# A change to a kernel

A Trainium2 kernel in Tile for eight cores. Each change is traced through the code before it is run; then its result is given, and at the end why.

## The inputs

From the reference program:

~~~python
D_MODEL = 2048
BATCH = 1
SEQ = 256
DEPTH = 2
DEC_BATCH = 1
DEC_SEQ = 512
PAST_LEN = 128
HEAD_DIM = 64
N_HEADS_TOTAL = D_MODEL // HEAD_DIM
H_C = N_HEADS_TOTAL // 4
H_A = (N_HEADS_TOTAL - H_C) // 2
H_B = N_HEADS_TOTAL - H_C - H_A
KV_A = H_A // 4
KV_B = H_B // 4
KV_C = H_C // 4
C_PATTERNS = ((128, 1), (512, 4), (2048, 16))
N_C_GROUPS = len(C_PATTERNS)
D_MIX = (H_A + H_B + H_C) * HEAD_DIM
BLOCK = 128
WIN_A = 128
GRID_W = 64
ROPE_THETA = 10000.0
T5_BUCKETS = 32
T5_MAX_DISTANCE = 1024
N_BIAS_HEADS = H_A + N_C_GROUPS * H_C
RMS_EPS = 1e-6
NEG_INF = -1e30
SPLIT_SIZES = (
    H_A * HEAD_DIM, KV_A * HEAD_DIM, KV_A * HEAD_DIM, H_A * HEAD_DIM,
    H_B * HEAD_DIM, KV_B * HEAD_DIM, KV_B * HEAD_DIM, H_B * HEAD_DIM,
    N_C_GROUPS * H_C * HEAD_DIM, N_C_GROUPS * KV_C * HEAD_DIM, N_C_GROUPS * KV_C * HEAD_DIM, H_C * HEAD_DIM,
)
D_IN_PROJ = sum(SPLIT_SIZES)
kernel_name = "hybrid_parallel_group_encoder"
_drawn_inputs = setup_float32
def setup_float32(seed: int = 0) -> dict:
    key = jax.random.key(0)
    ks = jax.random.split(key, 13)
    f32 = jnp.float32
    return {
        "x_prompt": jax.random.normal(ks[0], (BATCH, SEQ, D_MODEL), f32),
        "x_sample": jax.random.normal(ks[1], (DEC_BATCH, DEC_SEQ, D_MODEL), f32),
        "ln_g": 1.0 + 0.05 * jax.random.normal(ks[2], (DEPTH, D_MODEL), f32),
        "w_in": jax.random.normal(ks[3], (DEPTH, D_MODEL, D_IN_PROJ), f32) * D_MODEL ** -0.5,
        "q_norm_a": 1.0 + 0.05 * jax.random.normal(ks[4], (DEPTH, HEAD_DIM), f32),
        "k_norm_a": 1.0 + 0.05 * jax.random.normal(ks[5], (DEPTH, HEAD_DIM), f32),
        "sink_a": 0.5 * jax.random.normal(ks[6], (DEPTH, H_A), f32),
        "q_norm_b": 1.0 + 0.05 * jax.random.normal(ks[7], (DEPTH, HEAD_DIM), f32),
        "k_norm_b": 1.0 + 0.05 * jax.random.normal(ks[8], (DEPTH, HEAD_DIM), f32),
        "q_norm_c": 1.0 + 0.05 * jax.random.normal(ks[9], (DEPTH, HEAD_DIM), f32),
        "k_norm_c": 1.0 + 0.05 * jax.random.normal(ks[10], (DEPTH, HEAD_DIM), f32),
        "rel_bias": 0.1 * jax.random.normal(ks[11], (T5_BUCKETS, N_BIAS_HEADS), f32),
        "w_out": jax.random.normal(ks[12], (DEPTH, D_MIX, D_MODEL), f32) * D_MIX ** -0.5,
    }
def setup_float32(seed=0):
    import zlib
    import numpy as np
    out = dict(_drawn_inputs(seed))
    spreads = {}
    factors = {'ln_g': 6.004,
     'q_norm_a': 8.0,
     'k_norm_a': 8.0,
     'sink_a': 8.0,
     'q_norm_b': 8.0,
     'k_norm_b': 8.0,
     'q_norm_c': 8.0,
     'k_norm_c': 8.0,
     'rel_bias': 8.0}
    for name, (base, spread) in spreads.items():
        noise = np.random.default_rng([zlib.crc32(name.encode()), seed]).standard_normal(out[name].shape)
        drawn = base * np.exp(spread * noise) if base else spread * noise
        out[name] = jnp.asarray(drawn.astype(out[name].dtype))
    for name, factor in factors.items():
        out[name] = (out[name] * factor).astype(out[name].dtype)
    return out
def setup_inputs():
    return {k: jnp.asarray(v).astype(jnp.bfloat16) for k, v in setup_float32(0).items()}
~~~

## The kernel

This version passes the check below. Parts that the changes do not touch are left out, as marked.

~~~python
import contextlib
import math
import numpy as np
import ml_dtypes
import concourse.bass as bass
from concourse import mybir
dt = mybir.dt
ALU = mybir.AluOpType
ACTF = mybir.ActivationFunctionType
AX = mybir.AxisListType
F32, F32R, F16, BF = dt.float32, dt.float32r, dt.float16, dt.bfloat16
ALL = [list(range(8))]
EPS = 1e-6
NEG = -1e30
TOK = 768
NCH = 16
S_U2 = 1.0 / 64.0
# ... lines 18 to 22 left out
def _bucket(rel):
    half, me = 16, 8
    n = np.abs(rel)
    lr = np.log(np.maximum(n, 1).astype(np.float32) / np.float32(me)).astype(np.float32)
    lr = lr / np.float32(math.log(1024 / me))
    large = np.minimum(me + (lr * np.float32(half - me)).astype(np.int32), half - 1)
    return np.where(rel > 0, half, 0) + np.where(n < me, n, large)
def _onehot(lines):
    out = np.zeros((33, len(lines) * 256), np.float32)
    for i, (d, ok) in enumerate(lines):
# ... lines 33 to 39 left out
def _consts():
# ... lines 41 to 55 left out
    cos = np.ones((2, 128, TOK), np.float32)
    sin = np.zeros((2, 128, TOK), np.float32)
    for p in range(64):
        pos = row if p < 32 else col
        ang = (pos * inv[p % 16]).astype(np.float32)
        s = np.sin(ang) * (-1.0 if p % 32 < 16 else 1.0)
        for ty, off in ((1, 0), (1, 64)):
            cos[ty, off + p] = np.cos(ang)
            sin[ty, off + p] = s
    c["cos"], c["sin"] = cos, sin
    fl = np.zeros((8, 128, 8), np.float32)
    for pid in range(8):
        a = 1.0 if pid < 4 else 0.0
        j = pid // 2
        fl[pid, :, 0] = a
        fl[pid, :, 1] = 1 - a
        fl[pid, :, 2] = NEG * (1 - a)
        fl[pid, :, 3] = 1.0 if j == 0 else 0.0
        fl[pid, :, 4] = 1.0 if j == 1 else 0.0
        fl[pid, :, 5] = 1.0 if j >= 2 else 0.0
        fl[pid, :, 6] = NEG * a
    c["flags"] = fl
# ... lines 78 to 81 left out
    c["bones"] = bo
    return c
def kernel(tc, ins, outs):
    nc = tc.nc
    pid = nc.partition_id()
    def within(e, lo, hi_):
        return nc.s_assert_within(e, lo, hi_, skip_runtime_bounds_check_because="pid is in range(8)")
    hi = pid // 4
    rem = within(pid - hi * 4, 0, 3)
    jj = within(pid // 2 - hi * 2, 0, 1)
    cj = pid // 6
    half = within(pid - (pid // 2) * 2, 0, 1)
    ab_base = hi * 1920
    cst = {k: nc.inline_tensor(v, name="cst_" + k) for k, v in _consts().items()}
    cst = {k: (v.ap() if hasattr(v, "ap") and callable(v.ap) else v) for k, v in cst.items()}
    SB = tc.tile_pool(name="sb", bufs=1)
    UP = tc.tile_pool(name="up", bufs=1)
    ST = tc.tile_pool(name="st", bufs=1)
    WK = tc.tile_pool(name="wk", bufs=2)
    PB = tc.tile_pool(name="pb", bufs=2, space=bass.MemoryType.PSUM)
    PX = tc.tile_pool(name="px", bufs=4, space=bass.MemoryType.PSUM)
    DR = tc.tile_pool(name="dr", bufs=1, space=bass.MemoryType.DRAM)
    with SB as sb, UP as up, WK as wk, PB as pb, PX as px, DR as dr, contextlib.ExitStack() as es_:
        st = es_.enter_context(ST)
        nc.scalar.preload_act_table_set("natural_log_exp_and_others")
        id32 = sb.tile([128, 128], F32, name="id32", tag="id32")
        nc.sync.dma_start(out=id32[:], in_=cst["ident"][:, :])
        id16 = sb.tile([128, 128], F16, name="id16", tag="id16")
        idb = sb.tile([128, 128], BF, name="idb", tag="idb")
# ... lines 111 to 146 stand in the diff
            koff = 768 + 1920 * jj + 4608 * hi - 1856 * cj
            voff = 960 + 1920 * jj + 4800 * hi - 1856 * cj
            ko = [within(koff + 64 * x + 64 * x * hi, 0, 6592) for x in range(3)]
            vo = [within(voff + 64 * x + 64 * x * hi, 0, 6592) for x in range(3)]
            qo = ab_base + 192 * rem
            qc = [3840 + 512 * g + 64 * pid for g in range(3)]
            pieces = [
                [(0, ko[0], 64), (64, ko[1], 64)],
                [(0, ko[2], 64), (64, vo[2], 64)],
                [(0, vo[0], 64), (64, vo[1], 64)],
                [(0, qo, 64), (64, qc[0], 64)],
                [(0, qo + 64, 64), (64, qc[1], 64)],
                [(0, qo + 128, 64), (64, qc[2], 64)],
                [(0, qo + 1152, 128)],
                [(0, qo + 1280, 64), (64, 6144 + 64 * pid, 64)],
            ]
            wts = []
            for i, pc in enumerate(pieces):
                t = sb.tile([128, NCH, 128], BF, name=f"w{l}_{i}", tag="w", bufs=5)
                for d0, c0, n in pc:
                    nc.sync.dma_start(out=t[:, :, d0:d0 + n], in_=W[:, :, bass.ds(c0, n)])
                wts.append(t)
            wo = sb.tile([128, 8, 2, 256], BF, name=f"wo{l}", tag="wo")
            ab = w_out[l][0:1536, bass.ds(pid * 256, 256)].rearrange("(r s) c -> s r c", s=192)
            cc_ = w_out[l][1536:2048, bass.ds(pid * 256, 256)].rearrange("(r s) c -> s r c", s=64)
            nc.sync.dma_start(out=wo[:, :, 0, :], in_=ab[0:128])
            nc.sync.dma_start(out=wo[0:64, :, 1, :], in_=ab[128:192])
            nc.sync.dma_start(out=wo[64:128, :, 1, :], in_=cc_)
            return wts, wo
        weights = load_w(0)
        bo32 = wk.tile([128, 128], F32, name="bo32", tag="bo32", bufs=1)
        nc.sync.dma_start(out=bo32[:], in_=cst["bones"][:, :])
        bones = sb.tile([128, 128], F32R, name="bones", tag="bones")
        nc.vector.tensor_copy(out=bones[:], in_=bo32[:])
        ones32 = sb.tile([128, 128], F32, name="ones32", tag="ones32")
        nc.vector.memset(ones32[:], 1.0)
        onesr = sb.tile([128, 128], F32R, name="onesr", tag="onesr")
        nc.vector.tensor_copy(out=onesr[:], in_=ones32[:])
        ones_s = sb.tile([128, 128], F32R, name="ones_s", tag="ones_s")
        nc.vector.tensor_scalar(out=ones_s[:], in0=ones32[:], scalar1=1.0 / (16 * 2048), scalar2=None, op0=ALU.mult)
# ... lines 187 to 200 stand in the diff
                nc.gpsimd.dma_start(out=sk[:], in_=ins["sink_a"][l:l + 1, bass.ds(rem * 3, 3)].to_broadcast([128, 3]))
                s2 = sb.tile([128, 3], F32, name=f"sk{l}", tag=f"sk{l}")
                nc.vector.tensor_scalar(out=s2[:], in0=sk[:], scalar1=flags[:, 0:1], scalar2=flags[:, 2:3], op0=ALU.mult, op1=ALU.add)
                sinks.append(s2)
            rbs = sb.tile([33, 6], BF, name="rbs", tag="rbs")
            nc.vector.memset(rbs[:], NEG)
            nc.gpsimd.dma_start(out=rbs[0:32, 0:3], in_=ins["rel_bias"][:, bass.ds(rem * 3, 3)])
# ... lines 208 to 251 stand in the diff
        msb = pb.tile([128, TOK], F32, name="msb", tag="big")
        for b in range(6):
            dg = wk.tile([128, 128], F32, name="dg", tag="dg32", bufs=1)
            nc.vector.tensor_scalar(out=dg[:], in0=id32[:], scalar1=ms[:, b:b + 1], scalar2=1.0 / 2048, op0=ALU.mult, op1=ALU.mult)
            nc.tensor.matmul(msb[:, b * 128:(b + 1) * 128], ones32[:], dg[:], start=True, stop=True)
        eb, rb = stats(msb, 1.0)
        es_.close()
        es_.__enter__()
        late = es_.enter_context(tc.tile_pool(name="late", bufs=1, reuse_waits="tile"))
        TAB, TABP, TG = [], [], []
        def bias_tables():
            rbf = sb.tile([33, 6], BF, name="rbf", tag="rbf")
            nc.vector.tensor_scalar(out=rbf[:, 0:3], in0=rbs[:, 0:3], scalar1=flags[0:33, 0:1], scalar2=None, op0=ALU.mult)
            nc.vector.tensor_copy(out=rbf[:, 3:6], in_=rbs[:, 3:6])
            rrep = sb.tile([33, 6, 128], BF, name="rrep", tag="rrep")
            nc.vector.tensor_copy(out=rrep[:], in_=rbf[:].unsqueeze(2).to_broadcast([33, 6, 128]))
            def skew(d, L, p0, n):
                o = p0 * L + 127
                return d[o:o + n * (L - 1)].rearrange("(p l) -> p l", l=L - 1)
            def build(oh, L, segs, nm):
                lin = wk.tile([128, 1792], BF, name="lin", tag="lin", bufs=1)
                for slot, c0, c1 in segs:
                    for c in range(c0, c1, 512):
                        w_ = min(512, c1 - c)
                        ps = px.tile([128, 512], F32, name="psl", tag="aux")
                        nc.tensor.matmul(ps[:, :w_], rrep[:, slot, :], oh[:, c:c + w_], start=True, stop=True)
                        nc.scalar.copy(out=lin[:, c:c + w_], in_=ps[:, :w_])
                d = dr.tile([128 * L + 256], BF, name=nm, tag=nm)
                nc.sync.dma_start(out=d[0:128 * L].rearrange("(p l) -> p l", l=L), in_=lin[:, 0:L])
                return d
            def main_tables(d, L, i):
                ts = sb.tile([128, 7, 128], BF, name=f"tab{i}", tag=f"tab{i}")
                nc.sync.dma_start(out=ts[:, 0:6, :], in_=skew(d, L, 0, 128)[:, 0:1536].rearrange("p (d j) -> p d j", j=256)[:, :, 0:128])
                nc.sync.dma_start(out=ts[:, 6, :], in_=skew(d, L, 0, 128)[:, 1536:1664])
                tp = sb.tile([128, 6, 64], BF, name=f"tabp{i}", tag=f"tabp{i}")
# ... lines 287 to 291 left out
            oha = wk.tile([33, 1792], BF, name="oha", tag="rr")
            nc.sync.dma_start(out=oha[:], in_=cst["oh_ab"][:, :])
            for i in range(3):
                d = build(oha, 1792, [(i, 0, 1792)], f"sk_ab{i}")
                ts, tp = main_tables(d, 1792, i)
                TAB.append(ts)
                TABP.append(tp)
            ohc = wk.tile([33, 1792], BF, name="ohc", tag="rr")
            nc.sync.dma_start(out=ohc[:], in_=cst["oh_c"][:, 0:1792])
            d = build(ohc, 1792, [(3, 0, 1792)], "sk_c0")
            ts, tp = main_tables(d, 1792, 3)
            TAB.append(ts)
            TABP.append(tp)
            ohd = wk.tile([33, 1536], BF, name="ohd", tag="rr")
            nc.sync.dma_start(out=ohd[:], in_=cst["oh_c"][:, 1792:3328])
            d = build(ohd, 1536, [(4, 0, 768), (5, 768, 1536)], "sk_c1")
            tg = sb.tile([128, 2, 128], BF, name="tg", tag="tg")
            for k in range(2):
                nc.sync.dma_start(out=tg[:, k, :], in_=skew(d, 1536, 0, 128)[:, k * 768 + 256:k * 768 + 384])
            tgp = sb.tile([128, 4, 64], BF, name="tgp", tag="tgp")
            for rl in range(2):
                sp = skew(d, 1536, rl * 64, 64)
                for k in range(2):
                    o = k * 768 + (1 - rl) * 256
                    nc.sync.dma_start(out=tgp[rl * 64:rl * 64 + 64, 2 * k, :], in_=sp[:, o:o + 64])
                    nc.sync.dma_start(out=tgp[rl * 64:rl * 64 + 64, 2 * k + 1, :], in_=sp[:, o + 256:o + 320])
            TG.append((tg, tgp))
# ... lines 319 to 328 stand in the diff
                    nc.tensor.transpose(ps[:, b * 128:(b + 1) * 128], xo[:, b, t * 128:(t + 1) * 128], idb[:])
                nc.vector.tensor_copy(out=xres[:, t, :], in_=ps[:])
        cast_rr = [0]
        def proj(l, wt, u, dyn):
            if l == 0:
                wr = []
                for q in range(4):
                    t = wk.tile([128, 4, 128], F32R, name="wr", tag="wr", bufs=5)
                    eng = (nc.gpsimd, nc.vector)[cast_rr[0] % 2]
                    cast_rr[0] += 1
                    eng.tensor_copy(out=t[:], in_=wt[:, q * 4:q * 4 + 4, :])
                    wr.append(t)
# ... lines 341 to 413 stand in the diff
                n = cc.remote_dma_broadcast_einops(kd[:, 0:128, :], kA[:], remote_sem=sm, repeat="R p c -> S R p c")
                n += cc.remote_dma_broadcast_einops(kd[:, 128:192, :], kB[:], remote_sem=sm, repeat="R p c -> S R p c")
# ... lines 416 to 447 stand in the diff
                    sd, x64 = hi * 2 + 4, (i - 3) * 64
                nc.sync.dma_start(out=dst, in_=kd[bass.ds(sd, 2), bass.ds(x64, 64), :].rearrange("h r t -> r h t"))
                for h_ in range(2):
                    vsrc = vall[:, bass.ds(sd + h_, 1), :].rearrange("p o (b c) -> p (o b) c", c=192)
                    nc.gpsimd.tensor_copy(out=V[:, h_ * 3:h_ * 3 + 3, i, :], in_=vsrc[:, :, bass.ds(x64, 64)])
            if l == 0:
                bias_tables()
                load_res()
            ev = [0]
            def unit(qblks, segs, nkb, vmap, ph, mt, qc0, sink, mix):
                nq = len(qblks)
                s = pb.tile([128, 2, 512], F32, name="s", tag="big")
                sf = s[:].rearrange("p a b -> p (a b)")
                width = max(c0 + n for c0, n, *_ in segs[0])
                for jq in range(nq):
                    for c0, n, i, ks, bias in segs[jq]:
                        p0 = (i // 3) * 64
                        o = sf[:, jq * 512 + c0:jq * 512 + c0 + n]
                        nc.tensor.matmul(o, qt[i % 3][p0:p0 + 64, qblks[jq] * 128:qblks[jq] * 128 + 128], kt[i % 3][p0:p0 + 64, ks:ks + n], start=True, stop=False)
                        nc.tensor.matmul(o, idb[:], bias, start=False, stop=True)
                sv = (lambda jq: s[:, jq, 0:width]) if nq == 2 else (lambda jq: sf[:, 0:width])
                mx = wk.tile([128, 2], F32, name="mx", tag="mx", bufs=4)
                if nq == 2:
                    nc.vector.reduce_max(out=mx[:, 0:2], in_=s[:, :, 0:width], axis=AX.X)
                else:
                    nc.vector.reduce_max(out=mx[:, 0:1], in_=sf[:, 0:width], axis=AX.X)
                nm = wk.tile([128, 2], F32, name="nm", tag="nm", bufs=4)
                if sink is None:
                    nc.vector.tensor_scalar(out=nm[:, :nq], in0=mx[:, :nq], scalar1=-1.0, scalar2=None, op0=ALU.mult)
                else:
                    nc.vector.tensor_scalar(out=nm[:, :nq], in0=mx[:, :nq], scalar1=sink, scalar2=-1.0, op0=ALU.max, op1=ALU.mult)
                p = wk.tile([128, 1024], F16, name="p", tag="p", bufs=2)
                den = wk.tile([128, 2], F32, name="den", tag="den", bufs=4)
                for jq in range(nq):
                    nc.scalar.activation(out=p[:, jq * 512:jq * 512 + width], in_=sv(jq), func=ACTF.Exp, bias=nm[:, jq:jq + 1], accum_out=den[:, jq:jq + 1])
                if sink is not None:
                    es = wk.tile([128, 2], F32, name="es", tag="es", bufs=4)
                    nc.scalar.activation(out=es[:, :nq], in_=nm[:, :nq], func=ACTF.Exp, bias=sink)
                    nc.vector.tensor_tensor(out=den[:, :nq], in0=den[:, :nq], in1=es[:, :nq], op=ALU.add)
                ri = wk.tile([128, 2], F32, name="ri", tag="ri", bufs=4)
                nc.vector.reciprocal(out=ri[:, :nq], in_=den[:, :nq])
                dg = wk.tile([128, 2, 128], F16, name="dgh", tag="dgh", bufs=3)
                for jq in range(nq):
                    nc.vector.tensor_scalar(out=dg[:, jq, :], in0=id16[:], scalar1=ri[:, jq:jq + 1], scalar2=None, op0=ALU.mult)
                Q = nq * 128
                pt = wk.tile([128, 6, 256], F16, name="pt", tag="pt", bufs=2)
                per = 512 // Q
                for k0 in range(0, nkb, per):
                    kn = min(per, nkb - k0)
                    pp = px.tile([128, 512], F32, name="pp", tag="aux")
# ... lines 498 to 500 left out
                    dst = pt[:, k0:k0 + kn, 0:Q]
                    src = pp[:, 0:kn * Q].rearrange("p (k q) -> p k q", q=Q)
                    ev[0] += 1
                    if ev[0] % 3 == 0:
                        nc.vector.tensor_copy(out=dst, in_=src)
                    else:
                        nc.scalar.copy(out=dst, in_=src)
                y = px.tile([128, 256], F32, name="y", tag="aux")
                nmm = len(vmap)
                for m, (k, blk, slot, q0, q1) in enumerate(vmap):
                    nc.tensor.matmul(y[ph:ph + 64, q0:q1], V[:, blk, slot, :], pt[:, k, q0:q1], start=m == 0, stop=m == nmm - 1)
                nc.vector.scalar_tensor_tensor(out=mix[ph:ph + 64, mt, (qc0 - 256 if qc0 >= 256 else qc0):(qc0 - 256 if qc0 >= 256 else qc0) + Q], in0=y[ph:ph + 64, 0:Q], scalar=S_MIX, in1=sg[mt][ph:ph + 64, qc0:qc0 + Q], op0=ALU.mult, op1=ALU.mult)
# ... lines 513 to 520 left out
            mixS = late.tile([128, 2, 512], F16, name=f"mixS{l}", tag="mixS")
            mixP = late.tile([128, 2, 256], F16, name=f"mixP{l}", tag="mixP")
# ... lines 523 to 527 left out
            ab_s(2)
            mall = up.tile([128, 8, 2, TOK], F16, name=f"mall{l}", tag=f"mall{l}", offset=0)
            tg, tgp = TG[0]
            with tc.collective(replica_groups=ALL, shared_outs=[mall[:]], sems=2) as cc:
                for r in range(4):
                    unit([2 + r], [[(0, 512, 3, 256, fl(TAB[3][:, 3 - r:7 - r, :])), (512, 128, 4, 256 + r * 128, tg[:, 0, :]), (640, 128, 5, 256 + r * 128, tg[:, 1, :])]], 6,
                         [(k, 2 + k, 3, 0, 128) for k in range(4)] + [(4 + g, 2 + r, 4 + g, 0, 128) for g in range(2)], 64, 1, 256 + r * 128, None, mixS)
                n0 = cc.remote_dma_broadcast_einops(mall[:, :, :, 256:TOK], mixS[:], remote_sem=cc.sems[0], repeat="R p a t -> S p R a t")
                for i in range(3):
                    ab_p(i)
                unit([0, 1], [[(0, 256, 3, 0, fl(TABP[3][:, 2 - 2 * b:6 - 2 * b, :])), (256, 128, 4, b * 128, fl(tgp[:, 0:2, :])), (384, 128, 5, b * 128, fl(tgp[:, 2:4, :]))] for b in range(2)], 4,
                     [(0, 0, 3, 0, 256), (1, 1, 3, 0, 256)] + [(2 + g, b, 4 + g, b * 128, b * 128 + 128) for g in range(2) for b in range(2)], 64, 1, 0, None, mixP)
                n1 = cc.remote_dma_broadcast_einops(mall[:, :, :, 0:256], mixP[:], remote_sem=cc.sems[1], repeat="R p a t -> S p R a t")
                cc.wait_inc(cc.sems[0], n0, acquire=[mall[:, :, :, 256:TOK]])
                cc.wait_inc(cc.sems[1], n1, acquire=[mall[:, :, :, 0:256]])
            return wo, mall
        wo, mall = layer(0, u1, weights, eb, rb)
        weights1 = load_w(1)
        u2 = up.tile([128, 8, 2, TOK], F16, name="u2", tag="u2", offset=24576)
        pall = wk.tile([128, TOK], F32, name="pall", tag="w768")
        with tc.collective(replica_groups=ALL, shared_outs=[u2[:], pall[:]], sems=2) as cc:
            ns = []
            for pi, (c0, c1, mx_) in enumerate(((256, TOK, "mixS"), (0, 256, "mixP"))):
                N = c1 - c0
                u2l = late.tile([128, 2, N], F16, name=f"u2l{pi}", tag=mx_)
                acc = pb.tile([128, 2, 512], F32, name="acc", tag="big")
                sqs = []
                for t in range(2):
                    for k in range(16):
                        nc.tensor.matmul(acc[:, t, :N], wo[:, k // 2, k % 2, t * 128:(t + 1) * 128], mall[:, k // 2, k % 2, c0:c1], start=k == 0, stop=k == 15)
                    nc.vector.scalar_tensor_tensor(out=xres[:, t, c0:c1], in0=acc[:, t, :N], scalar=1.0 / S_MIX, in1=xres[:, t, c0:c1], op0=ALU.mult, op1=ALU.add)
                    nc.scalar.activation(out=u2l[:, t, :], in_=xres[:, t, c0:c1], func=ACTF.Copy, scale=gl2f[:, t:t + 1])
                    sq = wk.tile([128, TOK], F32R, name="sq", tag="sqr")
                    nc.gpsimd.tensor_tensor(out=sq[:, :N], in0=xres[:, t, c0:c1], in1=xres[:, t, c0:c1], op=ALU.mult)
                    sqs.append(sq)
                part = wk.tile([16, 512], F32, name="part", tag="part", bufs=1)
                ps = px.tile([128, 512], F32, name="pss", tag="aux")
                for t in range(2):
                    nc.tensor.matmul(ps[:, :N], onesr[:], sqs[t][:, :N], start=t == 0, stop=t == 1)
                nc.vector.tensor_copy(out=part[:, :N], in_=ps[0:16, :N])
                n = cc.remote_dma_broadcast_einops(u2[:, :, :, c0:c1], u2l[:], remote_sem=cc.sems[pi], repeat="R p a t -> S p R a t")
                n += cc.remote_dma_broadcast_einops(pall[:, c0:c1], part[:, :N], remote_sem=cc.sems[pi], repeat="R p c -> S (R p) c")
                ns.append((n, c0, c1))
            for pi, (n, c0, c1) in enumerate(ns):
                cc.wait_inc(cc.sems[pi], n, acquire=[u2[:, :, :, c0:c1], pall[:, c0:c1]])
        pallr = wk.tile([128, TOK], F32R, name="pallr", tag="sqr")
        nc.vector.tensor_copy(out=pallr[:], in_=pall[:])
        msb2 = pb.tile([128, TOK], F32, name="msb", tag="big")
        for a, b in ((0, 512), (512, TOK)):
            nc.tensor.matmul(msb2[:, a:b], ones_s[:], pallr[:, a:b], start=True, stop=True)
        eb2, rb2 = stats(msb2, S_U2)
        wo, mall = layer(1, u2[:].rearrange("p r a t -> p (r a) t"), weights1, eb2, rb2)
        oall = up.tile([128, 8, 6, 256], BF, name="oall", tag="oall", offset=24576)
        os_ = outs[0].rearrange("o (i r) c -> r (o i) c", r=4), outs[1].rearrange("o (i r) c -> r (o i) c", r=4)
        xf = late.tile([128, 6, 256], BF, name="xf", tag="kt0")
        with tc.collective(replica_groups=ALL, shared_outs=[oall[:]], sems=6) as cc:
            ns = []
            for b in (2, 3, 4, 5, 0, 1):
                ps = px.tile([128, 256], F32, name="pso", tag="aux")
                for k in range(16):
                    nc.tensor.matmul(ps[:], mall[:, k // 2, k % 2, b * 128:(b + 1) * 128], wo[:, k // 2, k % 2, :], start=k == 0, stop=k == 15)
                xt = px.tile([128, 256], F32, name="xt", tag="aux")
                for t in range(2):
                    nc.tensor.transpose(xt[:, t * 128:(t + 1) * 128], xres[:, t, b * 128:(b + 1) * 128], id32[:])
                xs_ = wk.tile([128, 256], F32, name="xs_", tag="rr")
                nc.scalar.copy(out=xs_[:], in_=xt[:])
                nc.vector.scalar_tensor_tensor(out=xf[:, b, :], in0=ps[:], scalar=1.0 / S_MIX, in1=xs_[:], op0=ALU.mult, op1=ALU.add)
                n = cc.remote_dma_broadcast_einops(oall[:, :, b, :], xf[:, b, :], remote_sem=cc.sems[b], repeat="R p c -> S p R c")
                ns.append((b, n))
# ... lines 597 to 604 left out
~~~

## The check

Each version is built for the chip and then run in the instruction-level simulator with its race detector on. The run must end, and the outputs must be finite and agree with the reference within bounds. A version can fail by a data race, a semaphore race, a deadlock, NaN or inf, wrong values, a read of memory that it has not written, or a refusal by the build. The simulator fills memory that was never written with NaN and refuses most reads of bytes that still belong to an earlier tile. Tile gives a tile its slot at its first write; tiles of one tag take their slots in the order in which the code first writes them, while other ready work may be reordered; a deadlock over slots is found when the kernel is built.

## Change 1, to the kernel above

~~~diff
--- before.py
+++ after.py
@@ -111,36 +111,45 @@
         nc.vector.tensor_copy(out=id16[:], in_=id32[:])
         nc.vector.tensor_copy(out=idb[:], in_=id32[:])
         xs = ins["x_prompt"].rearrange("o (i r) c -> r (o i) c", r=4), ins["x_sample"].rearrange("o (i r) c -> r (o i) c", r=4)
-        def load_x(c):
-            t = st.tile([128, 6, 512], BF, name="xn", tag="xn", bufs=2)
-            for r in range(4):
-                pl = slice((r % 2) * 64, (r % 2) * 64 + 64)
-                nc.sync.dma_start(out=t[pl, r // 2, :], in_=xs[0][r][:, c * 512:(c + 1) * 512])
-                nc.scalar.dma_start(out=t[:, 2 + r, :], in_=xs[1][r][:, c * 512:(c + 1) * 512])
-            return t
-        xn = [load_x(c) for c in range(2)]
-        gl = sb.tile([128, NCH], BF, name="gl", tag="gl")
-        with nc.allow_non_contiguous_dma(reason="small"):
-            nc.gpsimd.dma_start(out=gl[:], in_=ins["ln_g"][0].rearrange("(t p) -> p t", p=128))
+        XR = ins["x_prompt"].rearrange("o (i a b) c -> b (o i) a c", a=2, b=2), ins["x_sample"].rearrange("o (i r) c -> (o i) r c", r=4)
+        def load_x(t, cs):
+            for b in range(2):
+                nc.sync.dma_start(out=t[b * 64:b * 64 + 64, 0:2, :], in_=XR[0][b][:, :, cs])
+            nc.sync.dma_start(out=t[:, 2:6, :], in_=XR[1][:, :, cs])
+        xn = []
+        for c in range(4):
+            t = st.tile([128, 6, 512], BF, name="xn", tag="xn", bufs=4)
+            load_x(t, slice(c * 512, (c + 1) * 512))
+            xn.append(t)
+        glr = sb.tile([16, 128], BF, name="glr", tag="glr")
+        nc.scalar.dma_start(out=glr[:], in_=ins["ln_g"][0].rearrange("(t p) -> t p", p=128))
+        nt = sb.tile([14, 128], BF, name="nt", tag="nt")
+        for i, n in enumerate(("k_norm_a", "k_norm_b", "k_norm_c", "q_norm_a", "q_norm_b", "q_norm_c")):
+            nc.scalar.dma_start(out=nt[2 * i:2 * i + 2, :].rearrange("l (d p) -> l d p", d=2), in_=ins[n][:, :].unsqueeze(1).to_broadcast([2, 2, 64]))
+        nc.scalar.dma_start(out=nt[12:14, :], in_=ins["ln_g"][1][bass.ds(pid * 256, 256)].rearrange("(t p) -> t p", p=128))
+        pg = px.tile([128, 16], BF, name="pg", tag="aux")
+        nc.tensor.transpose(pg[:], glr[:], idb[0:16, 0:16])
         glf = sb.tile([128, NCH], F32, name="glf", tag="glf")
-        nc.vector.tensor_copy(out=glf[:], in_=gl[:])
+        nc.vector.tensor_copy(out=glf[:], in_=pg[:])
+        pn = px.tile([128, 14], BF, name="pn", tag="aux")
+        nc.tensor.transpose(pn[:], nt[:], idb[0:14, 0:14])
+        nvf = sb.tile([128, 14], F32, name="nvf", tag="nvf")
+        nc.vector.tensor_copy(out=nvf[:], in_=pn[:])
         u1 = up.tile([128, NCH, TOK], F32R, name="u1", tag="u1", offset=0)
         ms4 = sb.tile([128, 6, 4], F32, name="ms4", tag="ms4")
         for c in range(4):
-            if c >= 2:
-                xn.append(load_x(c))
-            for b in range(6):
-                junk = wk.tile([128, 512], BF, name="junk", tag="rr")
-                nc.scalar.activation(out=junk[:], in_=xn[c][:, b, :], func=ACTF.Square, accum_out=ms4[:, b, c:c + 1])
             for k in range(4):
                 kt = c * 4 + k
                 ps = px.tile([128, TOK], BF, name="pst", tag="aux")
                 for b in range(6):
                     nc.tensor.transpose(ps[:, b * 128:(b + 1) * 128], xn[c][:, b, k * 128:(k + 1) * 128], idb[:])
-                if kt % 2 == 0:
+                if kt % 3 != 1:
                     nc.vector.tensor_scalar(out=u1[:, kt, :], in0=ps[:], scalar1=glf[:, kt:kt + 1], scalar2=None, op0=ALU.mult)
                 else:
                     nc.scalar.activation(out=u1[:, kt, :], in_=ps[:], func=ACTF.Copy, scale=glf[:, kt:kt + 1])
+            for b in range(6):
+                junk = wk.tile([128, 512], BF, name="junk", tag="rr")
+                nc.scalar.activation(out=junk[:], in_=xn[c][:, b, :], func=ACTF.Square, accum_out=ms4[:, b, c:c + 1])
         w_in, w_out = ins["w_in"], ins["w_out"]
         def load_w(l):
             W = w_in[l].rearrange("(t p) c -> p t c", p=128)
@@ -187,14 +196,6 @@
         flags = sb.tile([128, 8], F32, name="flags", tag="flags")
         nc.sync.dma_start(out=flags[:], in_=cst["flags"][bass.ds(pid, 1), :, :].rearrange("o p f -> (o p) f"))
         with nc.allow_non_contiguous_dma(reason="small"):
-            gl2 = sb.tile([128, 2], BF, name="gl2", tag="gl2")
-            nc.gpsimd.dma_start(out=gl2[:], in_=ins["ln_g"][1][bass.ds(pid * 256, 256)].rearrange("(t p) -> p t", p=128))
-            nv = {}
-            for n in ("k_norm_a", "k_norm_b", "k_norm_c", "q_norm_a", "q_norm_b", "q_norm_c"):
-                t = sb.tile([128, 2], BF, name=n, tag=n)
-                nc.gpsimd.dma_start(out=t[0:64, :], in_=ins[n].rearrange("l p -> p l"))
-                nc.gpsimd.dma_start(out=t[64:128, :], in_=ins[n].rearrange("l p -> p l"))
-                nv[n] = t
             sinks = []
             for l in range(2):
                 sk = sb.tile([128, 3], BF, name=f"skb{l}", tag=f"skb{l}")
@@ -208,44 +209,56 @@
             for g in range(3):
                 nc.gpsimd.dma_start(out=rbs[0:32, 3 + g:4 + g], in_=ins["rel_bias"][:, bass.ds(12 + 8 * g + pid, 1)])
         gl2f = sb.tile([128, 2], F32, name="gl2f", tag="gl2f")
-        nc.vector.tensor_scalar(out=gl2f[:], in0=gl2[:], scalar1=S_U2, scalar2=None, op0=ALU.mult)
+        nc.vector.tensor_scalar(out=gl2f[:], in0=nvf[:, 12:14], scalar1=S_U2, scalar2=None, op0=ALU.mult)
+        SWAP = [(i + 16) % 32 for i in range(32)]
         qgain, kgain = [], []
         for l in range(2):
-            ga = sb.tile([128, 3], F32, name=f"qg{l}", tag=f"qg{l}")
-            t1 = wk.tile([128, 1], F32, name="t1", tag="tiny")
-            nc.vector.tensor_scalar(out=t1[:], in0=nv["q_norm_a"][:, l:l + 1], scalar1=flags[:, 0:1], scalar2=0.125, op0=ALU.mult, op1=ALU.mult)
-            t2 = wk.tile([128, 1], F32, name="t2", tag="tiny2")
-            nc.vector.tensor_scalar(out=t2[:], in0=nv["q_norm_b"][:, l:l + 1], scalar1=flags[:, 1:2], scalar2=0.125, op0=ALU.mult, op1=ALU.mult)
-            nc.vector.tensor_tensor(out=ga[:, 0:1], in0=t1[:], in1=t2[:], op=ALU.add)
-            nc.vector.tensor_scalar(out=ga[:, 2:3], in0=nv["q_norm_c"][:, l:l + 1], scalar1=0.125, scalar2=None, op0=ALU.mult)
-            nc.vector.tensor_copy(out=ga[0:64, 1:2], in_=ga[0:64, 0:1])
-            nc.vector.tensor_copy(out=ga[64:128, 1:2], in_=ga[64:128, 2:3])
+            nv = {n: nvf[:, 2 * i + l:2 * i + l + 1] for i, n in enumerate(("ka", "kb", "kc", "qa", "qb", "qc"))}
+            ga = sb.tile([128, 2], F32, name=f"qg{l}", tag=f"qg{l}")
+            t1 = wk.tile([128, 2], F32, name="t1", tag="tiny")
+            nc.vector.tensor_scalar(out=t1[0:64, 0:1], in0=nv["qa"][0:64], scalar1=flags[0:64, 0:1], scalar2=0.125, op0=ALU.mult, op1=ALU.mult)
+            nc.vector.tensor_scalar(out=t1[0:64, 1:2], in0=nv["qb"][0:64], scalar1=flags[0:64, 1:2], scalar2=0.125, op0=ALU.mult, op1=ALU.mult)
+            nc.vector.tensor_tensor(out=ga[0:64, 0:1], in0=t1[0:64, 0:1], in1=t1[0:64, 1:2], op=ALU.add)
+            nc.vector.tensor_scalar(out=ga[64:128, 0:1], in0=nv["qc"][64:128], scalar1=0.125, scalar2=None, op0=ALU.mult)
+            nc.vector.stream_shuffle(out=ga[:, 1:2], in_=ga[:, 0:1], mask=SWAP)
             qgain.append(ga)
-            ka = sb.tile([128, 1], F32, name=f"kg{l}", tag=f"kg{l}")
+            ka = sb.tile([128, 2], F32, name=f"kg{l}", tag=f"kg{l}")
             t3 = wk.tile([128, 3], F32, name="t3", tag="tiny3")
-            for i, n in enumerate(("k_norm_a", "k_norm_b", "k_norm_c")):
-                nc.vector.tensor_scalar(out=t3[:, i:i + 1], in0=nv[n][:, l:l + 1], scalar1=flags[:, 3 + i:4 + i], scalar2=None, op0=ALU.mult)
-            nc.vector.reduce_sum(out=ka[:], in_=t3[:], axis=AX.X)
+            for i, n in enumerate(("ka", "kb", "kc")):
+                nc.vector.tensor_scalar(out=t3[:, i:i + 1], in0=nv[n], scalar1=flags[:, 3 + i:4 + i], scalar2=None, op0=ALU.mult)
+            nc.vector.reduce_sum(out=ka[:, 0:1], in_=t3[:], axis=AX.X)
+            nc.vector.stream_shuffle(out=ka[:, 1:2], in_=ka[:, 0:1], mask=SWAP)
             kgain.append(ka)
-        cq = sb.tile([128, TOK], F32, name="cq", tag="cq")
-        sq_ = sb.tile([128, TOK], F32, name="sq_", tag="sq_")
-        nc.sync.dma_start(out=cq[:], in_=cst["cos"][bass.ds(hi, 1)].rearrange("o p t -> (o p) t"))
-        nc.sync.dma_start(out=sq_[:], in_=cst["sin"][bass.ds(hi, 1)].rearrange("o p t -> (o p) t"))
-        ck = sb.tile([128, 384], F32, name="ck", tag="ck")
-        sk_ = sb.tile([128, 384], F32, name="sk_", tag="sk_")
         kty = within(jj - cj, 0, 1)
-        nc.sync.dma_start(out=ck[:], in_=cst["cos"][bass.ds(kty, 1), :, bass.ds(half * 384, 384)].rearrange("o p t -> (o p) t"))
-        nc.sync.dma_start(out=sk_[:], in_=cst["sin"][bass.ds(kty, 1), :, bass.ds(half * 384, 384)].rearrange("o p t -> (o p) t"))
+        def rope_tables(l):
+            D = F32 if l == 0 else F16
+            m = 1 if l == 0 else 2
+            out = []
+            for nm, N, gains in (("k", 384, kgain[l]), ("q", TOK, qgain[l])):
+                for cs, g in (("cos", 0), ("sin", 1)):
+                    if nm == "q" and cs == "sin":
+                        P = 64
+                    else:
+                        P = 128
+                    b = wk.tile([128, TOK], F32, name="rtb", tag="w768")
+                    if nm == "k":
+                        nc.sync.dma_start(out=b[:, :N], in_=cst[cs][bass.ds(kty, 1), :, bass.ds(half * 384, 384)].rearrange("o p t -> (o p) t"))
+                    else:
+                        nc.sync.dma_start(out=b[0:64, :], in_=cst[cs][bass.ds(hi, 1), 0:64, :].rearrange("o p t -> (o p) t"))
+                        if cs == "cos":
+                            nc.sync.dma_start(out=b[64:128, :], in_=cst[cs][0, 64:128, :])
+                    t = sb.tile([128, m * N], D, name=f"rt{nm}{cs}{l}", tag=f"rt{nm}{cs}")
+                    nc.gpsimd.tensor_scalar(out=t[:P, 0:N], in0=b[:P, :N], scalar1=gains[:P, g:g + 1], scalar2=None, op0=ALU.mult)
+                    out.append(t)
+            return out
         def stats(ps, s):
-            me = wk.tile([128, TOK], F32, name="me", tag="w768")
-            nc.vector.tensor_scalar(out=me[:], in0=ps[:], scalar1=EPS, scalar2=None, op0=ALU.add)
-            eb = sb.tile([128, TOK], F32, name="epsb", tag="epsb")
-            nc.vector.tensor_scalar(out=eb[:], in0=me[:], scalar1=EPS * s * s, scalar2=None, op0=ALU.mult)
+            eb = sb.tile([1, TOK], F32R, name="epsb", tag="epsb")
+            nc.vector.tensor_scalar(out=eb[:], in0=ps[0:1, :], scalar1=EPS, scalar2=EPS * s * s, op0=ALU.add, op1=ALU.mult)
+            epb = sb.tile([128, 1], F32, name="epb", tag="epb")
+            nc.vector.memset(epb[:], EPS * s * s)
             rb = sb.tile([128, TOK], F32, name="rb", tag="rb")
-            nc.scalar.activation(out=rb[:], in_=me[:], func=ACTF.Ln)
+            nc.scalar.activation(out=rb[:], in_=ps[:], func=ACTF.Ln, scale=s * s, bias=epb[:])
             nc.scalar.activation(out=rb[:], in_=rb[:], func=ACTF.Exp, scale=-0.5)
-            if s != 1.0:
-                nc.vector.tensor_scalar(out=rb[:], in0=rb[:], scalar1=1.0 / s, scalar2=None, op0=ALU.mult)
             return eb, rb
         ms = sb.tile([128, 6], F32, name="ms", tag="ms")
         nc.vector.reduce_sum(out=ms[:], in_=ms4[:], axis=AX.X)
@@ -319,10 +332,7 @@
         xres = sb.tile([128, 2, TOK], F32, name="xres", tag="xres")
         def load_res():
             xo = wk.tile([128, 6, 256], BF, name="xo", tag="rr")
-            for r in range(4):
-                pl = slice((r % 2) * 64, (r % 2) * 64 + 64)
-                nc.sync.dma_start(out=xo[pl, r // 2, :], in_=xs[0][r][:, bass.ds(pid * 256, 256)])
-                nc.sync.dma_start(out=xo[:, 2 + r, :], in_=xs[1][r][:, bass.ds(pid * 256, 256)])
+            load_x(xo, bass.ds(pid * 256, 256))
             for t in range(2):
                 ps = px.tile([128, TOK], BF, name="pst", tag="aux")
                 for b in range(6):
@@ -341,73 +351,65 @@
                 lw = lambda kt: wr[kt // 4][:, kt % 4, :]
             else:
                 lw = lambda kt: wt[:, kt, :]
-            acc = pb.tile([128, TOK], F32, name="acc", tag="big")
+            acc = pb.tile([128, 1024], F32, name="acc", tag="big")
             if dyn:
                 for kt in range(NCH):
                     nc.tensor.matmul(acc[:, 0:384], lw(kt), u[:, kt, bass.ds(half * 384, 384)], start=kt == 0, stop=kt == NCH - 1)
-            else:
-                for kt in range(NCH):
-                    for (a, b), o in (((256, TOK), 0), ((0, 256), 512)):
-                        nc.tensor.matmul(acc[:, o:o + b - a], lw(kt), u[:, kt, a:b], start=kt == 0, stop=kt == NCH - 1)
-            return acc
-        SWAP = [(i + 16) % 32 for i in range(32)]
-        def normed(acc, N, eps_ap, gain, rope, dst, P=128, tail=False):
-            raw = wk.tile([128, TOK], F32, name="raw", tag="w768")
-            if N == TOK:
-                nc.scalar.copy(out=raw[:, 256:TOK], in_=acc[:, 0:512])
-                nc.scalar.copy(out=raw[:, 0:256], in_=acc[:, 512:TOK])
-            else:
-                nc.scalar.copy(out=raw[:, :N], in_=acc[:, :N])
+                return acc[:, 0:384]
+            for kt in range(NCH):
+                for a, b in ((0, 256), (256, TOK)):
+                    nc.tensor.matmul(acc[:, 256 + a:256 + b], lw(kt), u[:, kt, a:b], start=kt == 0, stop=kt == NCH - 1)
+            return acc[:, 256:1024]
+        def normed(l, acc, N, ebrow, cosg, sing, dst, P):
+            RD = F32 if l == 0 else F16
             sq = wk.tile([128, TOK], F32R, name="sq", tag="sqr")
-            nc.gpsimd.tensor_tensor(out=sq[:, :N], in0=raw[:, :N], in1=raw[:, :N], op=ALU.mult)
+            nc.scalar.activation(out=sq[:, :N], in_=acc, func=ACTF.Square)
+            raw = wk.tile([128, TOK], RD, name="raw", tag="w768")
+            nc.scalar.copy(out=raw[:, :N], in_=acc)
             r = wk.tile([128, TOK], F32, name="r", tag="rr")
-            for a in range(0, N, 512):
-                b = min(N, a + 512)
+            for a, b in ((0, 256), (256, TOK)) if N == TOK else ((0, N),):
                 ps = px.tile([128, 512], F32, name="pss", tag="aux")
-                nc.tensor.matmul(ps[:, :b - a], bones[:], sq[:, a:b], start=True, stop=True)
-                nc.vector.tensor_tensor(out=r[:, a:b], in0=ps[:, :b - a], in1=eps_ap(a, b), op=ALU.add)
-            nc.scalar.activation(out=r[:, :N], in_=r[:, :N], func=ACTF.Ln)
-            nc.scalar.activation(out=r[:, :N], in_=r[:, :N], func=ACTF.Exp, scale=-0.5)
-            if rope is None:
-                nc.vector.scalar_tensor_tensor(out=dst, in0=raw[:, :N], scalar=gain, in1=r[:, :N], op0=ALU.mult, op1=ALU.mult)
-                return raw
-            cs, sn = rope
-            qn = wk.tile([128, TOK], F32, name="qn", tag="w768")
-            nc.vector.scalar_tensor_tensor(out=qn[:P, :N], in0=raw[:P, :N], scalar=gain[:P, :], in1=r[:P, :N], op0=ALU.mult, op1=ALU.mult)
-            sh = wk.tile([128, TOK], F32, name="sh", tag="sqr")
-            nc.vector.stream_shuffle(out=sh[:P, :N], in_=qn[:P, :N], mask=SWAP)
-            nc.gpsimd.tensor_tensor(out=qn[:P, :N], in0=qn[:P, :N], in1=cs[:P, :N], op=ALU.mult)
-            nc.vector.tensor_tensor(out=sh[:P, :N], in0=sh[:P, :N], in1=sn[:P, :N], op=ALU.mult)
-            nc.vector.tensor_tensor(out=dst[:P], in0=qn[:P, :N], in1=sh[:P, :N], op=ALU.add)
-            if tail:
-                nc.vector.scalar_tensor_tensor(out=dst[P:128], in0=raw[P:128, :N], scalar=gain[P:128, :], in1=r[P:128, :N], op0=ALU.mult, op1=ALU.mult)
+                nc.tensor.matmul(ps[:, :b - a], bones[:], sq[:, a:b], start=True, stop=False)
+                nc.tensor.matmul(ps[:, :b - a], onesr[0:1, :], ebrow(a, b), start=False, stop=True)
+                nc.scalar.activation(out=r[:, a:b], in_=ps[:, :b - a], func=ACTF.Ln)
+            r2 = r if l == 0 else wk.tile([128, TOK], F16, name="r2", tag="rr")
+            nc.scalar.activation(out=r2[:, :N], in_=r[:, :N], func=ACTF.Exp, scale=-0.5)
+            t1 = wk.tile([128, TOK], RD, name="t1q", tag="w768")
+            (nc.gpsimd if l == 0 else nc.vector).tensor_tensor(out=t1[:, :N], in0=raw[:, :N], in1=cosg[:, :N], op=ALU.mult)
+            sh = wk.tile([128, TOK], RD, name="sh", tag="sqr")
+            nc.vector.stream_shuffle(out=sh[:P, :N], in_=raw[:P, :N], mask=SWAP)
+            nc.vector.tensor_tensor(out=sh[:P, :N], in0=sh[:P, :N], in1=sing[:P, :N], op=ALU.mult)
+            nc.vector.tensor_tensor(out=t1[:P, :N], in0=t1[:P, :N], in1=sh[:P, :N], op=ALU.add)
+            D = dst.shape[0]
+            nc.vector.tensor_tensor(out=dst, in0=t1[:D, :N], in1=r2[:D, :N], op=ALU.mult)
             return raw
         def layer(l, u, weights, eb, rb):
             wts, wo = weights
             hsl = bass.ds(half * 384, 384)
-            ebk = wk.tile([128, 384], F32, name="ebk", tag="ebk", bufs=1)
-            nc.gpsimd.tensor_copy(out=ebk[:], in_=eb[:, hsl])
+            KD = F32 if l == 0 else F16
+            QD = F32R if l == 0 else F16
+            ckg, skg, cqg, sqg = rope_tables(l)
             rbk = wk.tile([128, 384], F32, name="rbk", tag="rbk", bufs=1)
             nc.gpsimd.tensor_copy(out=rbk[:], in_=rb[:, hsl])
-            kA = sb.tile([128, 384], F32, name=f"kA{l}", tag="kA")
-            kB = sb.tile([64, 384], F32, name=f"kB{l}", tag="kB")
+            kA = sb.tile([128, 384], KD, name=f"kA{l}", tag="kA")
+            kB = sb.tile([64, 384], KD, name=f"kB{l}", tag="kB")
             vA = sb.tile([128, 384], F16, name=f"vA{l}", tag="vA")
             vB = sb.tile([128, 384], F16, name=f"vB{l}", tag="vB")
-            epk = lambda a, b: ebk[:, a:b]
+            ebk = lambda a, b: eb[0:1, hsl]
             acc = proj(l, wts[0], u, True)
-            normed(acc, 384, epk, kgain[l][:], (ck, sk_), kA[:])
+            normed(l, acc, 384, ebk, ckg, skg, kA[:], 128)
             acc = proj(l, wts[1], u, True)
-            raw = normed(acc, 384, epk, kgain[l][:], (ck, sk_), kB[:], P=64)
+            raw = normed(l, acc, 384, ebk, ckg, skg, kB[:], 64)
             nc.vector.tensor_tensor(out=vB[64:128, :], in0=raw[64:128, 0:384], in1=rbk[64:128, :], op=ALU.mult)
             acc = proj(l, wts[2], u, True)
-            nc.vector.tensor_tensor(out=vA[:], in0=acc[:, 0:384], in1=rbk[:], op=ALU.mult)
+            nc.vector.tensor_tensor(out=vA[:], in0=acc, in1=rbk[:], op=ALU.mult)
             vs = sb.tile([128, 3, 192], F16, name=f"vs{l}", tag="vs")
             pv = px.tile([128, 3, 192], F16, name="pv", tag="aux")
             for b in range(3):
                 nc.tensor.transpose(pv[:, b, 0:128], vA[:, b * 128:(b + 1) * 128], id16[:])
                 nc.tensor.transpose(pv[:, b, 128:192], vB[64:128, b * 128:(b + 1) * 128], id16[64:128, 64:128])
             nc.vector.tensor_copy(out=vs[:], in_=pv[:])
-            kd = dr.tile([8, 192, 384], F32, name=f"kd{l}", tag=f"kd{l}")
+            kd = dr.tile([8, 192, 384], KD, name=f"kd{l}", tag=f"kd{l}")
             vall = late.tile([128, 8, 576], F16, name=f"vall{l}", tag="vall")
             with tc.collective(replica_groups=ALL, shared_outs=[kd[:], vall[:]], sems=1) as cc:
                 (sm,) = cc.sems
@@ -416,32 +418,33 @@
                 n += cc.remote_dma_broadcast_einops(vall[:], vs[:].rearrange("p a b -> p (a b)"), remote_sem=sm, repeat="R p c -> S p R c")
                 cc.wait_inc(sm, n, acquire=[kd[:], vall[:]])
             qt, sg = [], []
-            epq = lambda a, b: eb[:, a:b]
+            ebq = lambda a, b: eb[0:1, a:b]
             def do_q(i):
-                t = late.tile([128, TOK], F32R, name=f"qt{i}_{l}", tag=f"qt{i}")
+                t = late.tile([128, TOK], QD, name=f"qt{i}_{l}", tag=f"qt{i}")
                 acc = proj(l, wts[3 + i], u, False)
-                normed(acc, TOK, epq, qgain[l][:, 1:2], (cq, sq_), t[:], P=64, tail=True)
+                normed(l, acc, TOK, ebq, cqg, sqg, t[:], 64)
                 qt.append(t)
             def do_g(i):
                 acc = proj(l, wts[6 + i], u, False)
                 t = late.tile([128, TOK], F16, name=f"sg{i}_{l}", tag=f"sg{i}")
-                gr = wk.tile([128, TOK], F32, name="gr", tag="w768")
-                nc.vector.tensor_tensor(out=gr[:, 256:TOK], in0=acc[:, 0:512], in1=rb[:, 256:TOK], op=ALU.mult)
-                nc.vector.tensor_tensor(out=gr[:, 0:256], in0=acc[:, 512:TOK], in1=rb[:, 0:256], op=ALU.mult)
+                gr = wk.tile([128, TOK], F16, name="gr", tag="w768")
+                nc.vector.tensor_tensor(out=gr[:], in0=acc, in1=rb[:], op=ALU.mult)
+                gc = wk.tile([128, TOK], F16, name="gc", tag="w768")
+                nc.vector.tensor_scalar(out=gc[:], in0=gr[:], scalar1=-40.0, scalar2=None, op0=ALU.max)
                 ge = wk.tile([128, TOK], F32, name="ge", tag="rr")
-                nc.gpsimd.tensor_scalar(out=ge[:], in0=gr[:], scalar1=-80.0, scalar2=None, op0=ALU.max)
-                nc.scalar.activation(out=ge[:], in_=ge[:], func=ACTF.Exp, scale=-1.0)
-                nc.gpsimd.tensor_scalar(out=ge[:], in0=ge[:], scalar1=1.0, scalar2=None, op0=ALU.add)
-                nc.vector.reciprocal(out=ge[:], in_=ge[:])
-                nc.gpsimd.tensor_tensor(out=t[:], in0=gr[:], in1=ge[:], op=ALU.mult)
+                nc.scalar.activation(out=ge[:], in_=gc[:], func=ACTF.Exp, scale=-1.0)
+                nc.scalar.activation(out=ge[:], in_=ge[:], func=ACTF.Ln, bias=1.0)
+                gs = wk.tile([128, TOK], F16, name="gs", tag="rr")
+                nc.scalar.activation(out=gs[:], in_=ge[:], func=ACTF.Exp, scale=-1.0)
+                nc.vector.tensor_tensor(out=t[:], in0=gr[:], in1=gs[:], op=ALU.mult)
                 sg.append(t)
             do_q(0)
             do_g(0)
-            kt = [late.tile([128, TOK], F32R, name=f"kt{i}_{l}", tag=f"kt{i}") for i in range(3)]
+            kt = [late.tile([128, TOK], QD, name=f"kt{i}_{l}", tag=f"kt{i}") for i in range(3)]
             V = late.tile([128, 6, 6, 64], F16, name=f"V{l}", tag="V")
             for i in (0, 3, 1, 4, 2, 5):
                 t, p0 = kt[i % 3], (i // 3) * 64
-                dst = t[p0:p0 + 64, :].bitcast(F32).rearrange("p (h t) -> p h t", h=2)
+                dst = (t[p0:p0 + 64, :].bitcast(F32) if l == 0 else t[p0:p0 + 64, :]).rearrange("p (h t) -> p h t", h=2)
                 if i < 3:
                     sd, x64 = hi * 2, within((rem * 3 + i) // 4, 0, 2) * 64
                 else:
~~~

### Trace

1. The hunks in order.
 - Loads: `load_x` now reads through the views `XR`; `xn` goes from 2 to 4 slots. `glr` [16,128] and `nt` [14,128] replace column loads of gains and are transposed into `pg` and `pn` (PSUM tag `aux`), then copied to `glf` and `nvf`. Squares follow transposes; the `kt` split becomes `kt % 3`.
 - `gl2` and the `nv` tiles go.
 - `qgain`/`kgain` become [128,2] (gain, swapped gain). `rope_tables` replaces `cq, sq_, ck, sk_`. `stats` yields a one-row F32R `eb`.
 - `load_res` calls `load_x`.
 - `proj` uses `acc` columns 256:1024; `normed` is rewritten; K, Q and `kd` become F16 in layer 1.
 - `do_g` uses Exp, Ln, Exp; `kt` and its `dst` depend on the layer.

2. Is the new row mapping the old one? In `"o (i a b) c -> b (o i) a c"` the token is 4i+2a+b. The old residue r=2a+b went to partitions `(r % 2) * 64` and block `r // 2`, which are b and a. The destination `t[b * 64:b * 64 + 64, 0:2, :]` is [64,2,512], as is the source. The sample side is [128,4,512] into blocks 2:6. In `load_res` the width is 256 on `xo` [128,6,256]. All six blocks are written before the transposes.

3. Is there space for four `xn` slots? Each is 6·512·2 = 6144 B, so `st` grows from 12288 to 24576 B. `es_.close()` precedes `late`, whose printed tags are qt 9216 + kt 9216 + sg 4608 + V 4608 + vall 9216 + mix 3072 = 39936 B. The later pool is larger and did not grow. In `sb`, tables of 9216 B replace tables of 9216 B (F16 with m=2 has equal bytes); in `wk`, `ebk` loses 1536 B against roughly 600 B of new small tiles in `sb`. No space failure.

4. Are the transposed gains right? Row 2i+l of `nt` holds `ins[n][l]` twice; rows 12:14 hold the `ln_g` slices. All 14 rows are written by the seven DMAs. `pn` is [128,14] BF from [14,128] with a 14×14 identity; `pg` is [128,16]. The Trainium skill's PSUM page warns that 2-byte transposes write two slots as one word: 14 and 16 are even, unit step, from a tile start, so each pair is an aligned word. `nvf[:, 2*i+l]` matches the dict order ka, kb, kc, qa, qb, qc. `nvf[:, 12:14]` is the old `gl2`.

5. Are the swapped gains right? Formerly `qn = raw*gain*r` was shuffled, giving raw[sw]·gain[sw]·r[sw]. Now `sh = raw[sw]·(sin·gain[sw])`, and r is applied at the end. `SWAP` stays inside 32 partitions and r is constant over a 64-partition head, if `bones` is the head block matrix (its lines are left out). `ga[0:64]` has the A/B gain and `ga[64:128]` the C gain, both times 0.125, as the old column 1. Both halves are written before the shuffle reads 128 rows. Equal.

6. Is every table byte that is read written? For k, P=128 and N=384. For q cos, rows 0:64 come from `hi` and rows 64:128 from `cst[cs][0, 64:128, :]`, which is ones for type 0. For q sin only rows 0:64 are loaded and written, and `normed` reads `sing[:P]` with P=64. In layer 1 the second half of [128, 2N] is never written, but reads stop at `:N`. GpSimd touches SBUF only. One printed form is new: `[bass.ds(hi, 1), 0:64, :].rearrange("o p t -> (o p) t")` merges a size-one dim whose stride (128 rows) differs from 64 rows. Mathematically nothing is lost, since o has one value; whether the builder merges it is not printed.

7. Does `stats` keep its meaning? Old `rb` was (m+EPS)^-0.5 / s. New: Ln(s²·m + EPS·s²), then exp(-0.5·), the same. `eb` = (m+EPS)·EPS·s². `epb` is memset on all 128 rows before Ln reads it. A wrong reciprocal of s would show here; with s=1/64 the result is 64·(m+EPS)^-0.5, as before.

8. PSUM in `proj`: a=0 writes columns 256:512 (bytes 1024–2047, bank 0); a=256 writes 512:1024 (bank 1). Each instruction stays in one bank, and the two open groups lie in different banks, so neither `start` clears the other. The returned 256:1024 skips the unwritten columns 0:256. The size is 4096 B, two banks, as the padded 3072 B was: 2·2 + 4 = 8 banks.

9. The eps matmul: `bones` with `start=True, stop=False`, then `onesr[0:1, :]` (K=1, M=128) with `eb[0:1, a:b]`, `start=False`. It covers the same columns and all 128 rows, so it adds eb[t] to every row. Both operands are F32R and start at partition 0. For k, `ebk` ignores a,b and returns 384 columns, matching the only pair (0,384). For q the pairs are 256 and 512 wide, each within one `pss` bank. Ln waits for the second matmul through the tile.

10. Slots, two each. `sqr`: sq then sh; sq is freed after its matmuls. `w768`: rtb four times, raw, t1q; the kB raw is kept until `vB`, and the next w768 tile is the first q `raw`, later in code. `rr`: r, r2 in layer 1; r is freed by Exp, r2 by the final multiply. `do_g`: gr, gc in `w768`; ge, gs in `rr`, and ge is freed by the Exp that writes gs. No allocation waits on a reader placed after itself. Layer 1's single-slot tables wait for layer 0's reads, which are all earlier.

11. `normed` outputs: `D = dst.shape[0]` is 128 for kA and q, 64 for kB. For q, rows 64:128 of t1 hold raw·gain without sin, then times r: the old `tail`. For kB, t1 rows 64:128 are finite and unused. The inputs of each vector instruction start together at partition 0, so the two-quadrant hazard is absent. The layer 1 shuffle is on F16; the Trainium skill's VectorE page lists a 2-byte STREAM_SHUFFLE.

12. Dtypes of the exchange: layer 0 has kd F32, with kt F32R bitcast; layer 1 has kd, kA, kB and kt all F16. The DMA does not cast in either. QK is F16×F16, and the bias is BF×BF in the same fp32 group. `kd` has a tag per layer.

13. Range: the gate exponent is clamped at -40, so exp(40)≈2.4e17 fits F32; Ln(1+·) ≤ about 40; exp(-40) goes to 0 in F16, finite. The immediate bias 1.0 is allowed by the ScalarE page. Layer 1 raw is scaled by 1/64, so F16 holds it. Precision: logits have spread about 64, and F16 error near 3e-4 per factor, worst for the common factor r2, moves a large logit by a few hundredths. That shifts some weights by several percent, in layer 1 only; the bound is not printed.

14. The riskiest access is the accumulated eps row feeding Ln, closed by `start=False, stop=True` over identical columns. What remains is F16 rounding of layer 1 logits, and the merge in step 6. No fault is established, so a pass is forecast.

Verdict before the run: it passes the check (chance of passing: 80 in 100).

### Result

The version deadlocked.

~~~text
concourse.bass_interp.DeadlockException: Deadlock detected!
Tile acc_1850 (needed by I-1851, InstMatmult from kernel.py::357) is waiting for a slot of tag 'big' of pool 'pb' (bufs=2); all of that tag's slots are held by acc_1779, acc_1814.
Tile w1_7_1633 (needed by I-1634, InstDMACopy from kernel.py::176) is waiting for a slot of tag 'w' of pool 'sb' (bufs=5); all of that tag's slots are held by w1_2_1619, w1_3_1622, w1_4_1625, w1_5_1628, w1_6_1631.
If the tiles on a line above must be live at the same time, raise bufs= for their tag or give some of them another tag.
Core 0, ins I-1635, InstDMACopy from kernel.py::176 deadlocked waiting for instruction I-1634, InstDMACopy from kernel.py::176 to start in instruction I-1635
Core 0, ins I-1637, InstDMACopy from kernel.py::181 deadlocked waiting for instruction I-1635, InstDMACopy from kernel.py::176 to start in instruction I-1637
Core 0, ins I-1638, InstDMACopy from kernel.py::182 deadlocked waiting for instruction I-1637, InstDMACopy from kernel.py::181 to start in instruction I-1638
Core 0, ins I-1639, InstDMACopy from kernel.py::183 deadlocked waiting for instruction I-1638, InstDMACopy from kernel.py::182 to start in instruction I-1639
Core 0, ins I-1757, InstDMACopy from kernel.py::245 deadlocked waiting for instruction I-1639, InstDMACopy from kernel.py::183 to start in instruction I-1757
Core 0, ins I-1759, InstTensorScalarPtr from kernel.py::251 deadlocked waiting for instruction I-1757, InstDMACopy from kernel.py::245 to complete in instruction I-1759
Core 0, ins I-1761, InstDMACopy from kernel.py::245 deadlocked waiting for instruction I-1757, InstDMACopy from kernel.py::245 to start in instruction I-1761
Core 0, ins I-1763, InstTensorScalarPtr from kernel.py::251 deadlocked waiting for instruction I-1761, InstDMACopy from kernel.py::245 to complete in instruction I-1763
[cut]
~~~

## Trying a fix

`acc_1850` is the third `acc` of layer 1, for `w1_2`. `acc_1779` and `acc_1814`, from `wts[0]` and `wts[1]`, hold both `big` slots. They are freed only after `normed` copies `acc` to `raw`, and `raw` shares the two slots of `w768` with the four earlier `rtb` tiles. I-1757, the first table load, must start behind I-1639 on the sync queue, which stands behind I-1634, the load of `w1_7`. That load needs the slot of `w1_2`, which only the matmuls into `acc_1850` free: a cycle. Layer 0 escapes it since casts into `wr` free its weights. The change set it off by putting `rope_tables` with `nc.sync` loads after `load_w(1)`; step 10 missed the shared queue. One repair is to let the table loads start while `w1_7` waits. Issuing all three forms from `nc.scalar` does so without more slots or bytes.

~~~diff
--- before.py
+++ after.py
@@ -243,9 +243,9 @@
                     b = wk.tile([128, TOK], F32, name="rtb", tag="w768")
                     if nm == "k":
-                        nc.sync.dma_start(out=b[:, :N], in_=cst[cs][bass.ds(kty, 1), :, bass.ds(half * 384, 384)].rearrange("o p t -> (o p) t"))
+                        nc.scalar.dma_start(out=b[:, :N], in_=cst[cs][bass.ds(kty, 1), :, bass.ds(half * 384, 384)].rearrange("o p t -> (o p) t"))
                     else:
-                        nc.sync.dma_start(out=b[0:64, :], in_=cst[cs][bass.ds(hi, 1), 0:64, :].rearrange("o p t -> (o p) t"))
+                        nc.scalar.dma_start(out=b[0:64, :], in_=cst[cs][bass.ds(hi, 1), 0:64, :].rearrange("o p t -> (o p) t"))
                         if cs == "cos":
-                            nc.sync.dma_start(out=b[64:128, :], in_=cst[cs][0, 64:128, :])
+                            nc.scalar.dma_start(out=b[64:128, :], in_=cst[cs][0, 64:128, :])
                     t = sb.tile([128, m * N], D, name=f"rt{nm}{cs}{l}", tag=f"rt{nm}{cs}")
                     nc.gpsimd.tensor_scalar(out=t[:P, 0:N], in0=b[:P, :N], scalar1=gains[:P, g:g + 1], scalar2=None, op0=ALU.mult)
~~~

The table loads no longer queue behind `w1_7`, so the four `rtb` tiles drain, `raw` gets its slot, both `acc` tiles are freed and `w1_2` follows. No printed sync load is needed between `load_w(1)` and the third projection. Slot counts and bytes stay the same. The new risk is a scalar-queue load waiting for an `rtb` slot, but its releases depend on earlier work only. F16 rounding in layer 1 remains untested and weighs most. Chance of passing: 80 in 100.

The patched version passed the check.

The run confirms that moving the three load forms off the sync queue removes the loop, and that the F16 change stays within bounds; nothing was run on a chip. The patch cures the fault and keeps the whole change. It gives up sync issue for the table loads, which now share the scalar queue. More slots for tag `w` would be another place, at 4096 B each, untried. No run tested the hunks apart.

## Why change 1 failed

Deciding rule: where loads issued from one queue each wait for the one before to start, as the message shows here, one that waits for a slot holds those behind it. The order is in the message; the slot rule is in the check's text.

Before the change, `cq`, `sq_`, `ck` and `sk_` were loaded once during setup, so no layer 1 table load stood behind the weight prefetch.

On a chip. The build stops while the instructions are being ordered, so no program exists and nothing reaches a chip.

The trace in hindsight. Step 10 is wrong: "No allocation waits on a reader placed after itself." It counted `sqr`, `w768`, `rr` and the tables, but not tag `w`. There, eight tiles over `bufs=5` make the last one wait for `wts[2]`'s reader, which is placed after it. Step 6 checked the bytes of the new `rtb` loads, not the queue that issues them. Step 14 is therefore wrong as well: its list of what remains, F16 rounding and the merge, leaves out this loop. The patched version passed with both of those unchanged. Step 3 also miscounts, without bearing on the result: `wts[6 + i]` over eight weight tiles allows two `sg` tiles, 3072 B and not 4608 B, so its sum for `late` is 38400 B.

In layer 0 the casts of the third weight tile need the second projection's matmuls to free `wr` slots, not a third `acc`. That difference between the layers was the place to look.

To carry over. When a change moves a DMA into a layer whose weights are prefetched on the same queue over fewer slots than tiles, find the reader that frees the last prefetch's slot and check that it does not need the moved DMA, shared tags included.
